# A change to a kernel

A Trainium2 kernel in raw Bass. Each change is traced through the code before it is run; then its result is given, and at the end why.

## The inputs

From the reference program:

~~~python
D_MODEL = 1024
BATCH = 1
SEQ = 256
DEPTH = 2
N_META = 16
BLOCK = 128
PAD = BLOCK - N_META
MLA_HEADS = 8
MLA_NOPE = 64
MLA_ROPE = 32
MLA_QK = MLA_NOPE + MLA_ROPE
MLA_V = 64
Q_LORA = 384
KV_LORA = 256
ROPE_BASE = 10000.0
FOX_HEADS = 8
FOX_DIM = 64
CONV_WIDTH = 3
D_FF = 4 * D_MODEL
EPS = 1e-6
NEG = -1e30
N_EVEN = (DEPTH + 1) // 2
N_ODD = DEPTH // 2
ATTN_SPLITS = (Q_LORA, KV_LORA, MLA_ROPE, FOX_HEADS * FOX_DIM, FOX_HEADS * FOX_DIM, FOX_HEADS * FOX_DIM, FOX_HEADS)
ATTN_IN = Q_LORA + KV_LORA + MLA_ROPE + 3 * FOX_HEADS * FOX_DIM + FOX_HEADS
MIX_OUT = MLA_HEADS * MLA_V + FOX_HEADS * FOX_DIM
N_MIXERS = 2
N_ATTN_LAYERS = (DEPTH + 1) // 2
N_MLSTM_LAYERS = DEPTH // 2
DA_HEADS = 8
DA_HEAD_DIM = 64
DA_V_DIM = 2 * DA_HEAD_DIM
DA_PROJ = 3 * DA_HEADS * 2 * DA_HEAD_DIM
Q_BLOCK = 128
REL_BUCKETS = 32
REL_MAX_DIST = 128
ML_HEADS = 4
ML_V_DIM = D_MODEL // ML_HEADS
ML_QK_DIM = ML_V_DIM // 2
ML_CHUNK = 64
CONV_WIDTH_2 = 4
D_FF_2 = 4 * D_MODEL
def setup_inputs(seed=0):
    out = dict(first_inputs(seed))
    for name, value in second_inputs(seed + 1).items():
        if name != "x":
            out[name + "_2"] = value
    return out
def setup_inputs(seed=0):
    import zlib
    import numpy as np
    out = dict(_drawn_inputs(seed))
    spreads = {}
    factors = {'g_mix': 3.331,
     'g_mlp': 3.057,
     'g_cq': 8.0,
     'g_ckv': 8.0,
     'g_q_mla': 8.0,
     'g_k_mla': 8.0,
     'g_q_fox': 8.0,
     'g_k_fox': 8.0,
     'b_forget': 64.0,
     'attn_lambda_q1_2': 200.0,
     'attn_lambda_k1_2': 3.395,
     'attn_lambda_q2_2': 23.208,
     'mlstm_norm_2': 13.216,
     'mlstm_b_i_2': 200.0,
     'mlstm_conv_b_2': 200.0,
     'mlstm_head_norm_2': 128.321,
     'rel_bias_2': 4.664,
     'attn_norm_2': 8.0,
     'attn_lambda_k2_2': 8.0,
     'attn_subln_2': 8.0,
     'mlp_norm_2': 8.0,
     'mlstm_conv_w_2': 4.613}
    for name, (base, spread) in spreads.items():
        noise = np.random.default_rng([zlib.crc32(name.encode()), seed]).standard_normal(out[name].shape)
        drawn = base * np.exp(spread * noise) if base else spread * noise
        out[name] = __import__('jax').numpy.asarray(drawn.astype(out[name].dtype))
    for name, factor in factors.items():
        out[name] = (out[name] * factor).astype(out[name].dtype)
    return out
~~~

## The kernel

This version passes the check below. Parts that the changes do not touch are left out, as marked.

~~~python
from contextlib import ExitStack
import concourse.bass as bass
from concourse import mybir
F32 = mybir.dt.float32
F32R = mybir.dt.float32r
ALU = mybir.AluOpType
ACT = mybir.ActivationFunctionType
P = 128
D = 1024
KB = D // P
N_META, SEQ = 16, 256
T = N_META + SEQ
HALO = N_META - 2
# ... lines 14 to 21 left out
HEADS = 8
# ... lines 23 to 25 left out
FOX = 64
# ... lines 27 to 29 left out
S = SEQ
# ... lines 31 to 37 left out
RING = 4
PSR = 4
# ... lines 40 to 70 left out
def plan():
# ... lines 72 to 84 left out
    add("a_of", "half", KB // 2, 2)
    add("a_om", "half", KB // 2, 2)
# ... lines 87 to 92 left out
    add("d_in", "std", 16, 2)
    add("d_v", "tok", 8, 2)
    add("d_out", "std", KB, 2)
# ... lines 96 to 116 left out
def build(nc, d, out):
    blocks, base = plan()
    n_blocks = len(blocks)
    B = {k: v[0] for k, v in base.items()}
# ... lines 121 to 124 left out
    counts = [("a_in", 19), ("a_uk", 16), ("a_of", 8), ("a_om", 8), ("up0", 32), ("dn0", 8), ("c_in", 24),
              ("c_out", 8), ("up1", 32), ("dn1", 8), ("d_in", 24), ("d_out", 8), ("up2", 32), ("dn2", 8),
# ... lines 127 to 133 left out
    FULL, HALOED, LAST = (0, T), (HALO, T - HALO), (N_META, S)
# ... lines 135 to 137 left out
    MLP = [HALOED, LAST, LAST, LAST]
    UPW = [d["w_mlp_up"][0], d["w_mlp_up"][1], d["mlp_w1_2"][0], d["mlp_w1_2"][1]]
    DNW = [d["w_mlp_down"][0], d["w_mlp_down"][1], d["mlp_w2_2"][0], d["mlp_w2_2"][1]]
    with ExitStack() as ctx:
# ... lines 142 to 147 left out
        PS = ctx.enter_context(nc.psum_tensor("PS", [P, 8, 512], F32))
# ... lines 149 to 228 left out
        w_hi, w_lo, w_used, psum_read = Z["w_hi"], Z["w_lo"], Z["w_used"], Z["psum_read"]
# ... lines 230 to 232 left out
        def raw_view(b):
# ... lines 234 to 241 left out
            if kind == "half":
# ... lines 243 to 248 left out
        def part_view(buf, b):
# ... lines 250 to 257 left out
            if kind in ("half", "tok"):
# ... lines 259 to 262 left out
        def half_view(view, half):
            n = view.shape[1] // 2
            return view[:, half * n:half * n + n]
# ... lines 266 to 278 left out
            return buf[:, i * S + m * w:i * S + (m + 1) * w]
        def d_tile_t(n, k=None):
            i = n % TS
            base = (n // TS * 3 + i) * P
            return d_pT[:, base:base + P * (i + 1)] if k is None else d_pT[:, base + k * P:base + (k + 1) * P]
        def d_score_bank(n):
            return 7 if n < 12 and n % 2 else 5
        def zb(buf, n):
            return buf[:, bass.ds(n * S, S)]
        def gain(n, k):
            which, col = GAIN[n]
            return (vec_a if which == "a" else vec_b)[:, bass.ds(k + col, 1)]
        def va(name, k=0, lo=0, hi=P):
            return vec_a[lo:hi, row_a[name] + k:row_a[name] + k + 1]
        def vb(name, k=0, lo=0, hi=P):
            return vec_b[lo:hi, row_b[name] + k:row_b[name] + k + 1]
        def f32(ap):
            return ap.bitcast(F32)
        def kpn(w):
# ... lines 298 to 304 stand in the diff
                return o + 2
            return (o + 1) % PSR if o < A_LEAD or o >= O["a_om"] else (o + 1) % 2
        def x_bank(k):
            return (k + 1) % 8
        N_A = 2 * HEADS * NT
        N_D = HEADS * TS
        M_BLOCKS = 3 * KB + 1
        M_TAIL = 3
        WARM = 24
        M_GATE = 4
        M_LAST = 22
        M_Z = (0, 1, 4, 5, None, 16, 17, 2, 3, 6, 7, 18, 19, 8, 9, 20, 21, 10, 11, 22, 23, 12, 13, 14, 15)
        QK_AT = (0, 2, 3, 1, 7, 9, 8, 10)
        QK_POOL = (2, 4, 7)
        QK_DVE = (0, 1, 3, 5, 6)
        CONV_AT = (0, 2, 8, 12, 14)
        QK_LOG = (2, 4, 8, 10, 13, 14, 16, 17)
        O_AT = (13, 14, 17, 18, 21)
        V_LAST = (6, 12, 16, 20)
        ROW_AT = (10, 13, 16, 19)
        S_AT = (11, 14, 17, 20)
        D_AT = (13, 16, 19, 22)
# ... lines 327 to 330 left out
        A_LEAD = 13
# ... lines 332 to 337 left out
        USED = {2 * j - 25: j for j in range(13, 19)} | {14 + 2 * u: 19 + u for u in range(HEADS)} | {32 + 4 * u: 27 + u for u in range(4)}
# ... lines 339 to 342 left out
        D_V_AT = (17, 19, 21, 23)
# ... lines 344 to 346 left out
        D_STEPS = 3 * KB
        D_T_BANK = 3
# ... lines 349 to 365 left out
        def o_bank(c, a):
            return (O["up3"] + FB - 4 + 2 * c + a + 1) % PSR
# ... lines 368 to 374 left out
        def _(sp):
# ... lines 376 to 401 left out
            half = HEADS * FOX // 2
# ... lines 403 to 405 left out
            linear("a_rest", wa, [fv, fq + half, fk + half, fv + half, 4 * P, 2 * P, 0])
# ... lines 407 to 409 left out
            for stage, rows in (("a_of", slice(KB // 2, KB)), ("a_om", slice(0, KB // 2))):
# ... lines 411 to 416 left out
            linear("d_in", d["attn_w_in_2"][0], [third * D + 2 * P * p for third, p in D_COLS])
            linear("d_out", d["attn_w_out_2"][0], range(0, D, 2 * P))
# ... lines 419 to 432 left out
        def _(act):
            A = nc.scalar.activation
            def split_hi(b, i=0, per=8):
                if b >= n_blocks:
                    return
                g = blocks[b][1]
                act.wait_ge(raw_ready[g % RAW], i * (16 * (per // 2 // RAW)) + 16 * (g // RAW + 1))
                if b >= RING:
                    act.wait_ge(w_used, i * per + (b - RING + 1))
                A(part_view(whi, b), raw_view(b), ACT.Copy).then_inc(w_hi, 1)
            def split_hi_half(b, half):
                if half == 0:
# ... lines 445 to 447 left out
                ins = A(half_view(part_view(whi, b), half), half_view(raw_view(b), half), ACT.Copy)
                if half:
# ... lines 450 to 461 left out
            def square(n, k, tok):
                act.wait_ge(Z["acc_ready"], 9 * n + k)
                A(sq[:, k % 2, 0:tok[1]], at(h, k, tok), ACT.Square).then_inc(Z["sq_ready"], 1)
# ... lines 465 to 475 left out
            def out_proj(stage, n, tok):
                for j in range(KB):
                    if j < KB - 1:
                        split_hi(B[stage] + j + RING)
                    residual(n, j, tok, (psum_read, O[stage] + j + 1))
                split_hi(B[stage] + KB - 1 + RING)
            def mlp(m, tok):
                up, dn, c0 = f"up{m}", f"dn{m}", FB * m
                def up_blocks(i):
                    for j in range(8):
                        if m:
                            split_hi(B[up] + j + RING + (8 * i if isinstance(i, int) else 0), 0 if isinstance(i, int) else i, 8)
# ... lines 488 to 491 left out
                        else:
# ... lines 493 to 496 left out
                            split_hi(B[up] + j + RING + (8 * i if isinstance(i, int) else 0), 0 if isinstance(i, int) else i, 8)
# ... lines 498 to 503 left out
                if m == 3:
                    for j in range(FB):
                        split_hi(B[dn] + j + RING)
# ... lines 507 to 510 left out
                with act.Fori(0, 2) as i:
                    for j in range(16):
                        if j < 15:
                            split_hi(B[dn] + j + RING, i, 16)
# ... lines 515 to 517 left out
                    split_hi(B[dn] + 15 + RING, i, 16)
# ... lines 519 to 543 left out
            split_hi(0)
            split_hi(1)
            for k in range(KB // 2, KB):
                x_high(k)
            split_hi(2)
            for k in range(KB // 2):
                x_square(k)
            split_hi(3)
            for k in range(KB // 2, KB):
                x_square(k)
            for b in (4, 5):
                split_hi(b)
# ... lines 556 to 596 left out
            for j in range(A_LEAD):
# ... lines 598 to 602 left out
                if j >= 2:
                    split_hi(B["a_in"] + j + RING)
# ... lines 605 to 618 left out
            for n in range(-1, N_A + 3):
# ... lines 620 to 632 left out
                for half in range(2):
                    if n - 1 - half in USED:
                        split_hi_half(USED[n - 1 - half] + RING, half)
                j = 12 + n // 2
                if 2 <= n <= 12 and n % 2 == 0:
                    act.wait_ge(psum_read, j + 1)
                    if j in LATENT:
                        c = LATENT[j]
                        g = va("g_cq", c) if c < CQB else va("g_ckv", c - CQB)
                        A(at(ch, c, FULL), a_z(z_in(j))[:, 0:T], ACT.Copy, scale=g).then_inc(Z["c_hi"], 1)
                        act.wait_ge(Z["rel_out"], 16)
                        A(LATENT_SQ[c], a_z(z_in(j))[:, 0:T], ACT.Square).then_inc(Z["c_sq"], 1)
                    else:
                        A(kpe[NOPE:QK, 2, :], kpe[NOPE:QK, 0, :], ACT.Square).then_inc(Z["c_sq"], 1)
                if n == 10:
                    act.wait_ge(Z["c_row"], 2)
                    A(lnv[:, :], rstd2[:, :], ACT.Ln).then_inc(Z["c_ln"], 1)
                    act.wait_ge(Z["c_ln"], 1)
                    A(lnv[:, :], lnv[:, :], ACT.Exp, scale=-0.5).then_inc(Z["c_ln"], 1)
# ... lines 652 to 664 stand in the diff
            norm(2, HALOED)
            for j in range(3 * KB):
                f = j % KB
                split_hi(B["c_in"] + j + RING)
                if KB <= j < 2 * KB:
                    act.wait_ge(psum_read, O["c_in"] + j + 1)
                    A(cy[:, f, :], gg[:, f, 0:S], ACT.Copy, scale=va("conv_w", f)).then_inc(Z["cc_w0"], 1)
                if j >= 2 * KB:
                    act.wait_ge(Z["cs_ready"], f + 1)
                    A(at(yh, f, LAST), cs[:, f % 2, :], ACT.Copy).then_inc(Z["y_hi"], 1)
            out_proj("c_out", 3, LAST)
            mlp(1, LAST)
            act.wait_ge(w_used, B["d_in"])
            act.wait_ge(Z["rel_spread"], 16)
            act.dma_start(dbias[:, :, :], bass.AP(rel_many.tensor, P - 1, [[HEADS * 3 * P - 1, P], [3 * P, HEADS], [1, S]]))\
                .then_inc(Z["bias_in"], 16)
            norm(4, LAST)
            def d_exp(n):
                act.wait_ge(Z["d_max"], n + 1)
# ... lines 684 to 693 left out
            def d_prob_t(n):
                w = P * (n % TS + 1)
                act.wait_ge(Z["d_t"], n + 1)
                A(d_tile_t(n), PS[:, D_T_BANK, 0:w], ACT.Copy).then_inc(Z["d_pt"], 1)
# ... lines 698 to 707 left out
                act.wait_ge(Z["d_ln"], hd + 1)
                A(d_rs[:, hd % 2, :], d_rs[:, hd % 2, :], ACT.Exp, scale=-0.5).then_inc(Z["d_rs"], 1)
            def d_rstd_last():
                act.wait_ge(Z["d_ss"], HEADS - 1)
                act.wait_ge(Z["d_res"], HEADS - 2)
                A(d_rs[:, :, :], PS[:, MISC, :].rearrange("p (a s) -> p a s", a=2), ACT.Ln, bias=lam[:, 7:8], scale=1.0 / P)\
                    .then_inc(Z["d_ln"], 1)
                act.wait_ge(Z["d_ln"], HEADS - 1)
                A(d_rs[:, :, :], d_rs[:, :, :], ACT.Exp, scale=-0.5).then_inc(Z["d_rs"], 1)
            def d_y_hi(hd):
                act.wait_ge(Z["d_res"], hd + 1)
                A(at(yh, hd, LAST), d_o[:, hd % 2, :], ACT.Copy).then_inc(Z["y_hi"], 1)
            for s in range(D_STEPS):
                for n in tiles_at(D_S_AT, s - 4):
                    d_prob_t(n)
                for hd in tiles_at(D_H_AT, s - 1):
                    d_square(hd)
                for hd in tiles_at(D_H_AT, s - 2):
# ... lines 726 to 732 stand in the diff
                    which, hd = D_QK[z]
                    if which == "q":
                        A(zb(dqh, hd), d_z(z), ACT.Copy).then_inc(Z["d_hi"], 1)
                    else:
                        if hd >= D_KEYS:
# ... lines 738 to 743 stand in the diff
                    d_weigh(n)
            d_prob_t(15)
            d_square(5)
            d_rstd(4)
            d_y_hi(3)
            d_square(6)
# ... lines 750 to 757 stand in the diff
            out_proj("d_out", 5, LAST)
            mlp(2, LAST)
            norm(6, LAST)
            def log_sum(t, x, done, n):
                A(t, x, ACT.Abs).then_inc(done, 1)
                act.wait_ge(done, n + 1)
                A(t, t, ACT.Exp, scale=-1.0).then_inc(done, 1)
                act.wait_ge(done, n + 2)
                A(t, t, ACT.Ln, bias=1.0).then_inc(done, 1)
            def gate_exp(f):
                act.wait_ge(Z["ms_arg"], f + 1)
                A(zb(og, f), zb(og, f), ACT.Exp).then_inc(Z["ms_done"], 1)
            def gate_log(f, j):
                act.wait_ge(psum_read, m_reads(j))
                if f >= 2:
                    act.wait_ge(Z["ms_arg"], f - 1)
                log_sum(act_r[:, f % 2, 0:S], zb(og, f), Z["ms_log"], 3 * f)
            def m_y_hi(hd):
# ... lines 776 to 805 left out
            def m_rstd(hd):
                r = hd % 2
                act.wait_ge(Z["m_ss"], hd + 1)
                A(m_rs[:, r, :], PS[:, MISC, S:2 * S], ACT.Ln, bias=eps[:, 0:1], scale=1.0 / ML_V).then_inc(Z["m_ln"], 1)
                act.wait_ge(Z["m_ln"], hd + 1)
                A(m_rs[:, r, :], m_rs[:, r, :], ACT.Exp, scale=-0.5).then_inc(Z["m_rs"], 1)
# ... lines 812 to 826 left out
                A(zb(mqk, f), zb(mz, f), ACT.Identity, bias=vb("mlstm_conv_b_2", f), scale=vb("mlstm_conv_w_2", 3 * KB + f))\
                    .then_inc(Z["mq_first"], 1)
            for j in range(M_LAST):
                if j - 1 in V_LAST:
                    m_read_values(V_LAST.index(j - 1))
                if j == M_GATE + 4:
                    act.wait_ge(Z["mg_rows"], 1)
                    act.dma_start(row_dram, mgate[:, 7:10:2, :]).then_inc(Z["row_out"], 16)
                if j == M_GATE + 5:
                    act.wait_ge(Z["row_out"], 16)
                    act.dma_start(m_row[:, 0, :, :], bass.AP(row_dram.tensor, 0, [[0, P], [S, 2], [1, S]])).then_inc(Z["row_in"], 16)
                    act.dma_start(m_row[:, 1:, :, :], bass.AP(row_dram.tensor, 2 * S, [[0, P], [2 * S, ML_HEADS - 1], [S, 2], [1, S]]))\
                        .then_inc(Z["rows_in"], 16)
                if j - 1 in D_AT:
                    m_den_log(D_AT.index(j - 1))
                if j == M_GATE + 2:
                    act.wait_ge(psum_read, m_reads(M_GATE))
                    A(mgate[:, 2, :], mgate[:, 1, :], ACT.Abs, bias=vb("mlstm_b_f_2", 0, 0, ML_HEADS)).then_inc(Z["mg_ln"], 1)
                    act.wait_ge(Z["mg_ln"], 1)
# ... lines 846 to 855 stand in the diff
                if j - 1 in D_AT:
                    m_square(D_AT.index(j - 1))
                if j in CONV_AT:
                    conv_first(QK_DVE[CONV_AT.index(j)])
                if j - 2 in QK_LOG:
                    qk_exp(QK_LOG.index(j - 2))
                if j - 1 in G_AT:
                    m_y_hi(G_AT.index(j - 1))
                if j in QK_LOG:
                    qk_log(QK_LOG.index(j))
                if j - 1 in L_AT:
                    gate_exp(L_AT.index(j - 1))
                if j in L_AT:
                    gate_log(L_AT.index(j), O_AT[L_AT.index(j)])
            split_hi(B["m_in"] + 22 + RING)
            gate_exp(4)
            gate_log(5, 22)
            m_den_log(3)
            gate_exp(5)
            m_den_exp(3)
            m_square(3)
            split_hi(B["m_in"] + 23 + RING)
            m_y_hi(2)
            gate_log(6, 23)
            m_rstd(3)
# ... lines 881 to 883 left out
            split_hi(B["m_in"] + 24 + RING)
# ... lines 885 to 903 left out
        def _(dve):
# ... lines 905 to 926 left out
            def split_lo(b, i=0, per=8):
                if b >= n_blocks:
                    return
                dve.wait_ge(w_hi, i * per + (b + 1))
                V.tensor_tensor(part_view(wlo, b), raw_view(b), f32(part_view(whi, b)), ALU.subtract).then_inc(w_lo, 1)
            def split_lo_half(b, half):
                dve.wait_ge(w_hi, b + 1)
                ins = V.tensor_tensor(half_view(part_view(wlo, b), half), half_view(raw_view(b), half),
                                      f32(half_view(part_view(whi, b), half)), ALU.subtract)
                if half:
                    ins.then_inc(w_lo, 1)
            def low_part(n, k, tok, i=0):
                kk = i * 4 + k
                dve.wait_ge(Z["x_hi"], i * 4 + (8 * n + k + 1))
                stt(at(xl, kk, tok), at(h, kk, tok), gain(n, kk), f32(at(xh, kk, tok)), ALU.mult, ALU.subtract)\
                    .then_inc(Z["x_ready"], 1)
            def halves(o, bk):
                return V.tensor_reduce(o, PS[:, bk, :].rearrange("p (a t) -> p t a", a=2), mybir.AxisListType.X, ALU.add)
            def out_proj(stage, n, tok):
                for j in range(KB):
                    dve.wait_ge(w_used, B[stage] + j + 1)
                    if n == 1:
                        V.tensor_tensor(at(h, j, tok), PS[:, bank(stage, j), 0:tok[1]], at(h, j, tok), ALU.add).then_inc(psum_read, 1)
                    else:
                        b = bank(stage, j)
# ... lines 952 to 961 stand in the diff
                    def hid_low(j):
                        dve.wait_ge(Z["hid_hi"], i * 8 + (c0 + j + 1))
                        dve.wait_ge(Z["hid_sq"], i * 8 + (2 + c0 + j + 1))
                        V.tensor_tensor(hid(hl, i * 8 + j, tok[1]), act_s[:, j % 2, 0:tok[1]],
                                        f32(hid(hh, i * 8 + j, tok[1])), ALU.subtract).then_inc(Z["hid_ready"], 1)
                    for j in range(8):
                        if m:
                            dve.wait_ge(w_used, i * 8 + (B[up] + j + 1))
                            if m > 1 or j > 1:
                                dve.wait_ge(Z["relu_done"], i * 8 + (c0 - FB + j - 1))
                            halves(tmp[:, j % 2, 0:S], bank(up, j)).then_inc(psum_read, 1)
                            if j:
                                hid_low(j - 1)
                        split_lo(B[up] + j + RING + (8 * i if isinstance(i, int) else 0), 0 if isinstance(i, int) else i, 8)
                        if not m or j == 7:
                            hid_low(j)
                with dve.Fori(0, FB // 8 - (m == 3)) as i:
                    up_blocks(i)
# ... lines 980 to 982 left out
                if m == 3:
                    for j in range(FB):
                        split_lo(B[dn] + j + RING)
# ... lines 986 to 1004 left out
                with dve.Fori(0, 2) as i:
                    for j in range(16):
# ... lines 1007 to 1020 left out
                        if j % 8 < 6:
                            split_lo(B[dn] + j + RING, i, 16)
                        else:
                            low_part(2 * m + 2, o, tok, i)
                        if j % 8 == 7:
                            split_lo(B[dn] + j - 1 + RING, i, 16)
                            split_lo(B[dn] + j + RING, i, 16)
# ... lines 1028 to 1066 left out
            split_lo(0)
            x_copy(1)
            split_lo(1)
# ... lines 1070 to 1072 left out
            split_lo(2)
            for k in range(3, KB):
                x_copy(k)
            for b in (3, 4, 5):
                split_lo(b)
# ... lines 1078 to 1090 left out
            def fox_norm(u):
# ... lines 1092 to 1094 left out
                for e in range(2):
                    half = slice(FOX * e, FOX * e + FOX)
                    ins = stt((aq, ak)[k][0:FOX, 2 * a + e, :], z[half, 0:T], gqs[half, 2 * k:2 * k + 1], ars[half, u % 4, :],
# ... lines 1098 to 1146 left out
            for j in range(A_LEAD):
# ... lines 1148 to 1151 left out
                if 2 <= j < A_LEAD - 1:
                    split_lo(B["a_in"] + j + RING)
# ... lines 1154 to 1189 left out
            def add_out(stage, q, n_half):
                if q % 2:
                    dve.wait_ge(w_used, B[stage] + q // 2 + 1)
                else:
                    dve.wait_ge(Z["a_half"], n_half + q // 2 + 1)
                V.tensor_tensor(at(h, q, HALOED), PS[:, a_bank(O[stage] + q), 0:HALOED[1]], at(h, q, HALOED), ALU.add)\
                    .then_inc(psum_read, 1)
            swap = [(p + ROPE // 2) % ROPE for p in range(ROPE)]
            k0, k1 = kpe[NOPE:QK, 0, :], kpe[NOPE:QK, 1, :]
            sums = PS[:, MISC, 0:T]
            s_kv, r_kv, t = rstd2[NOPE:P, :], lnv[NOPE:P, :], gkv[NOPE:P, :]
            for n in range(-1, N_A + 3):
                v = n - 14
                if 2 <= n < 12 and n % 2 == 0:
                    a_read(12 + n // 2)
                if n == -1:
                    a_max(1)
                elif 0 < n < N_A - 1:
                    a_max(n + 1)
                if n == 12:
# ... lines 1210 to 1215 stand in the diff
                    mla_read(v)
                if n == 11:
                    dve.wait_ge(Z["c_ln"], 2)
                    step(mul(s_kv, s_kv, r_kv))
                    step(mul(t, s_kv, r_kv))
                if n == 13:
                    step(mul(t, t, r_kv))
                if n in (1, 2, 3):
                    fox_norm(4 + n)
                if n == 5:
                    step(V.tensor_scalar(k1, k0, va("g_k_mla", 0, NOPE, QK), None, ALU.mult))
                if n == 6:
                    step(V.stream_shuffle(kpe[QK:P, 1, :], k1, swap))
                    dve.wait_ge(Z["c_sum"], 1)
                    V.tensor_scalar(kpe[NOPE:NOPE + 1, 2, :], sums[NOPE:NOPE + 1, :], QK * EPS, None, ALU.add).then_inc(Z["c_row"], 1)
                if n == 7:
                    step(mul(k0, kpe[QK:P, 1, :], rope[QK:P, :]))
                if n == 8:
# ... lines 1234 to 1240 stand in the diff
                if n == 10:
                    dve.wait_ge(Z["c_sum"], 2)
                    step(V.tensor_scalar(rstd2[:, :], sums, 1.0 / KV_LORA, EPS, ALU.mult, ALU.add))
                    dve.wait_ge(Z["c_row"], 1)
                    both_rows = [x.unsqueeze(1).broadcast_to((1, 2, T)) for x in (kpe[NOPE:NOPE + 1, 2, :], rstd2[NOPE:NOPE + 1, :])]
                    mul(asq[NOPE:NOPE + 1, 2:4, :], *both_rows).then_inc(Z["c_row"], 1)
                if n == 13:
                    mul(k0, k1, rstd2[NOPE:QK, :])
                    step(mul(kpe[QK:P, 0, :], k1, rstd2[NOPE:QK, :]))
                if 0 <= n - 17 < N_MLA:
                    mla_norm(n - 17)
                if n >= NT and n % NT == 0:
                    a_scale(n // NT - 1)
                if n == 12:
                    step(V.tensor_scalar(t, t, -0.5, 1.5, ALU.mult, ALU.add))
                    mul(s_kv, s_kv, t)
                if 12 + n // 2 in LATENT and 2 <= n <= 12 and n % 2 == 0:
                    latent_low(12 + n // 2)
                if n >= 8 and (n - 8) % (2 * NT) == 0:
                    p = (n - 8) // (2 * NT)
                    bl = (p + 4) % 8
                    dve.wait_ge(Z["y_hi"], p + 1)
                    V.tensor_tensor(at(yl, bl, FULL), PS[:, SIDE, 0:T], f32(at(yh, bl, FULL)), ALU.subtract).then_inc(Z["y_ready"], 1)
# ... lines 1264 to 1270 stand in the diff
                add_out("a_om", q, n_half)
            low_part(1, 0, HALOED)
            low_part(1, 1, HALOED)
            split_lo(B["a_om"] + RING)
            add_out("a_om", 4, n_half)
            low_part(1, 2, HALOED)
            low_part(1, 3, HALOED)
            for q in (5, 6):
                add_out("a_om", q, n_half)
                low_part(1, q - 1, HALOED)
            split_lo(B["a_om"] + 1 + RING)
            add_out("a_om", 7, n_half)
            for q in (6, 7):
                low_part(1, q, HALOED)
            for b in (2, 3):
                split_lo(B["a_om"] + b + RING)
            mlp(0, HALOED)
            wide = HALOED[1]
            norm(2, HALOED, True)
            for j in range(3 * KB):
                f, bk = j % KB, bank("c_in", j)
                dve.wait_ge(w_used, B["c_in"] + j + 1)
                if j < KB:
                    mul(cg[:, f, :], PS[:, bk, 0:wide], rstd2[:, 0:wide]).then_inc(psum_read, 1)
                    split_lo(B["c_in"] + j + RING)
                elif j < 2 * KB:
# ... lines 1297 to 1299 left out
                    split_lo(B["c_in"] + j + RING)
# ... lines 1301 to 1303 left out
                else:
# ... lines 1305 to 1310 left out
                    split_lo(B["c_in"] + j + RING)
# ... lines 1312 to 1326 left out
            dve.wait_ge(w_used, B["d_in"])
# ... lines 1328 to 1354 left out
                    .then_inc(Z["d_res"], 1)
            def d_y_low(hd):
                dve.wait_ge(Z["y_hi"], 16 + hd + 1)
                V.tensor_tensor(at(yl, hd, LAST), d_o[:, hd % 2, :], f32(at(yh, hd, LAST)), ALU.subtract).then_inc(Z["y_ready"], 1)
            def d_read_values(p):
                dve.wait_ge(w_used, B["d_in"] + D_V_AT[p] + 1)
                if p == 0:
                    dve.wait_ge(Z["d_rtok"], 1)
                for a in range(TS):
                    V.tensor_scalar(dvt[:, a, p * 2 * P:(p + 1) * 2 * P], PS[:, bank("d_in", D_V_AT[p] - 1 + a), 0:S], d_rt[:, a:a + 1],
                                    None, ALU.mult).then_inc(psum_read, 1)
            def d_lows(z):
                which, hd = D_QK[z]
                if which == "q":
                    q = slice((hd - 1) * S, (hd + 1) * S)
                    V.tensor_tensor(dql[:, q].rearrange("p (f s) -> p f s", f=2), d_zs(z)[:, :, :],
                                    f32(dqh[:, q]).rearrange("p (f s) -> p f s", f=2), ALU.subtract).then_inc(Z["d_lo"], 2)
                else:
                    k = hd % D_KEYS
# ... lines 1374 to 1380 stand in the diff
                    d_prob(n)
                for n in tiles_at(D_S_AT, s - 1):
                    dve.wait_ge(Z["bias_in"], 16)
                    d_max(n)
                for n in tiles_at(D_S_AT, s - 2):
                    d_ratio(n)
                for hd in tiles_at(D_H_AT, s - 2):
                    d_scale(hd)
                for hd in tiles_at(D_H_AT, s - 3):
                    d_y_low(hd)
                for z in tiles_at(D_QK_AT, s):
                    if z >= 4:
                        dve.wait_ge(Z["d_lo"], z - 3)
                    dve.wait_ge(w_used, B["d_in"] + s + 1)
# ... lines 1395 to 1406 stand in the diff
            d_y_low(4)
            d_scale(6)
            d_y_low(5)
            d_scale(7)
            d_y_low(6)
            d_y_low(7)
            split_lo(B["d_in"] + D_STEPS - 1 + RING)
            out_proj("d_out", 5, LAST)
            mlp(2, LAST)
            norm(6, LAST)
            dve.wait_ge(w_used, B["m_in"])
            def m_args(hd):
                if hd == 0:
                    dve.wait_ge(Z["row_in"], 16)
                    dve.wait_ge(Z["m_causal"], 2)
                else:
                    dve.wait_ge(Z["rows_in"], 16)
                for j in range(TS):
                    stt(m_e[:, hd % 2, j, j * P:S], m_row[:, hd, 1, j * P:S], m_u[:, j, hd:hd + 1], m_cut[:, 0:S - j * P], ALU.add, ALU.min)\
# ... lines 1426 to 1488 left out
            def conv_rest(u):
# ... lines 1490 to 1494 left out
                for back in (1, 2, 3):
                    ins = stt(acc_f[:, back:], z_f[:, 0:S - back], vb("mlstm_conv_w_2", (3 - back) * KB + f), acc_f[:, back:],
                              ALU.mult, ALU.add)
                    if back < 3:
# ... lines 1499 to 1501 left out
            for j in range(M_LAST):
# ... lines 1503 to 1510 left out
                if j - 1 in D_AT:
                    m_divide(D_AT.index(j - 1))
                if j - 3 in D_AT:
                    m_scale(D_AT.index(j - 3))
# ... lines 1515 to 1525 left out
                split_lo(B["m_in"] + j + RING)
# ... lines 1527 to 1537 left out
            split_lo(B["m_in"] + 22 + RING)
# ... lines 1539 to 1542 left out
            split_lo(B["m_in"] + 23 + RING)
# ... lines 1544 to 1550 left out
            split_lo(B["m_in"] + 24 + RING)
# ... lines 1552 to 1569 left out
        def _(pool):
            Gp = nc.gpsimd
            def sums(n, count, loop=False):
# ... lines 1573 to 1575 left out
                def add(k, i=0):
                    if n in (3, 5, 7) and k < KB - 1:
                        pool.wait_ge(w_used, B[("c_out", "d_out", "m_out")[n // 2 - 1]] + k + 2)
# ... lines 1579 to 1628 left out
            sums(1, HALOED[1])
            squares(0, HALOED[1])
            sums(2, HALOED[1], True)
# ... lines 1632 to 1634 left out
            for m in (1, 2, 3):
# ... lines 1636 to 1639 left out
                if m == 1:
                    pool.wait_ge(w_used, B["d_in"])
# ... lines 1642 to 1646 left out
                if m == 2:
                    def conv_pool(u):
# ... lines 1649 to 1654 left out
                        for back in (1, 2, 3):
                            term = mt1[:, f * S:(f + 1) * S - back]
                            pool.wait_ge(Z["mq_odd_step"], 6 * u + 2 * back - 1)
                            Gp.tensor_scalar(term, z_f[:, 0:S - back], vb("mlstm_conv_w_2", (3 - back) * KB + f), None, ALU.mult)\
                                .then_inc(Z["mq_odd_step"], 1)
                            pool.wait_ge(Z["mq_odd_step"], 6 * u + 2 * back)
                            Gp.tensor_tensor(acc_f[:, back:], acc_f[:, back:], term, ALU.add)\
                                .then_inc(Z["mq_odd_step" if back < 3 else "mq_conv_odd"], 1)
# ... lines 1663 to 1672 left out
                    silu_pool(0)
                    silu_pool(1)
                    conv_pool(1)
                    silu_pool(2)
                    silu_pool(3)
                    conv_pool(2)
                    for c in range(4, KB):
                        silu_pool(c)
        @block.tensor
        def _(pe):
            mm = nc.tensor.matmul
            def product(b, k, cols, xs_hi, xs_lo, dst, first, last):
                whi_b, wlo_b = cols(whi[b % RING], k), cols(wlo[b % RING], k)
                mm(dst, whi_b, xs_hi, start=first, stop=False)
                mm(dst, whi_b, xs_lo, start=False, stop=False)
                return mm(dst, wlo_b, xs_hi, start=False, stop=last)
            def paired(b, k, xs_hi, xs_both, dst, first, last):
                mm(dst.rearrange("p (a t) -> p a t", a=2), std_cols(whi[b % RING], k), xs_both, start=first, stop=False)
                return mm(dst[:, S:2 * S], std_cols(wlo[b % RING], k), xs_hi, start=False, stop=last)
# ... lines 1692 to 1698 stand in the diff
                        hd = (V_LAST.index(j) if j in V_LAST else V_LAST.index(j + 1))
                        pe.wait_ge(Z["m_vread"], TS * hd + 1 + (j in V_LAST))
                    else:
                        pe.wait_ge(psum_read, m_reads(j))
                elif O[stage] + o >= back:
                    pe.wait_ge(psum_read, i + (O[stage] + o - back + 1))
            def linear(stage, j, xhi, xlo, tok, ready=None, i=0, o=None, pair=False):
                b = B[stage] + j
                o = j if o is None else o
                free_bank(stage, o, i)
                pe.wait_ge(w_lo, i + (b + 1))
                order = [k for k, _ in ready[1]] if ready else range(KB)
                for n, k in enumerate(order):
                    if ready:
                        pe.wait_ge(ready[0], ready[1][n][1])
                    if pair:
                        last = paired(b, k, at(xhi, k, tok), both(xhi, k, tok), PS[:, bank(stage, o), :], n == 0, n == KB - 1)
                    else:
# ... lines 1717 to 1797 left out
            def a_free(o):
                back = PSR if o < A_LEAD or o >= O["a_om"] + 4 else 2
# ... lines 1800 to 1802 left out
                if 2 <= o - O["a_om"] < 4:
                    pe.wait_ge(Z["a_max"], N_A - 3 + o - O["a_om"])
                elif o >= back:
                    pe.wait_ge(psum_read, o - back + 1)
# ... lines 1807 to 1825 left out
            def a_part(stage, q, ks):
# ... lines 1827 to 1830 left out
                for k in ks:
                    pe.wait_ge(Z["y_ready"], k + 1 + (4 if stage == "a_om" else 0))
                    kk = k + (0 if stage == "a_om" else 4)
                    last = product(b, k, half_cols(q), at(yh, kk, HALOED), at(yl, kk, HALOED), PS[:, a_bank(o), 0:HALOED[1]],
# ... lines 1835 to 1946 left out
            for n in range(N_A + 2):
# ... lines 1948 to 1978 left out
                elif 45 <= n < 47:
                    a_part("a_om", n - 45, range(2))
                elif n == 47:
                    a_part("a_om", 0, range(2, 3))
                    a_part("a_om", 1, range(2, 3))
                elif n > 47:
                    a_part("a_om", n - 46, range(3))
            for q in range(4):
                a_part("a_om", q, range(3, 4))
            for q in range(4, KB):
                a_part("a_om", q, range(4))
            mlp(0, HALOED)
            for j in range(3 * KB):
                linear("c_in", j, xh, xl, HALOED if j < 2 * KB else LAST, x_blocks(2) if j == 0 else None, pair=j >= 2 * KB)
                if j == 1:
                    norm(2, HALOED[1])
            out_proj("c_out", 1, LAST)
            mlp(1, LAST)
            def d_values_in(j):
                b = B["d_in"] + j
                half = 0 if j + 1 in D_V_AT else 1
                pe.wait_ge(w_lo, b + 1)
                for a in range(TS):
                    rows = (N_META + a * P, P)
                    dst = PS[:, bank("d_in", j - half + a), 0:S]
                    if half == 0:
                        free_bank("d_in", j + a)
                    for kk in range(KB // 2):
                        k = half * (KB // 2) + kk
# ... lines 2008 to 2013 left out
            def d_rstd_tokens():
                pe.wait_ge(psum_read, O["d_in"] + 1)
# ... lines 2016 to 2033 left out
            def d_transpose(n):
# ... lines 2035 to 2037 left out
                for k in range(n % TS + 1):
                    last = nc.tensor.transpose(PS[:, D_T_BANK, k * P:(k + 1) * P], d_a[:, n % 2, k * P:(k + 1) * P], ident[:, :])
                last.then_inc(Z["d_t"], 1)
            def d_output(n):
                hd, i = n // TS, n % TS
                pe.wait_ge(Z["d_pt"], n + 1)
                if i == 0:
                    pe.wait_ge(psum_read, O["d_in"] + D_V_AT[hd // 2] + 1)
# ... lines 2046 to 2067 left out
                pe.wait_ge(Z["d_osq"], HEADS)
                pe.wait_ge(Z["d_ln"], HEADS - 2)
                mm(PS[:, MISC, :].rearrange("p (a s) -> p a s", a=2), ones[:, :], d_sq[:, :, :], start=True, stop=True).then_inc(Z["d_ss"], 1)
            def d_out(j, ks):
                b = B["d_out"] + j
                if ks[0] == 0:
                    free_bank("d_out", j)
                    pe.wait_ge(w_lo, b + 1)
                    if j == 3:
                        pe.wait_ge(Z["d_res"], HEADS)
                for k in ks:
                    pe.wait_ge(Z["y_ready"], 16 + k + 1)
                    last = paired(b, k, at(yh, k, LAST), both(yh, k, LAST), PS[:, bank("d_out", j), :], k == 0, k == KB - 1)
                if ks[-1] == KB - 1:
                    last.then_inc(w_used, 1)
            linear_first("d_in", xh, xl, LAST, x_blocks(4))
            norm(4, S)
            for s in range(2, D_STEPS):
                if s in D_QK_AT:
# ... lines 2087 to 2093 stand in the diff
                for n in tiles_at(D_O_AT, s):
                    d_output(n)
                for n in tiles_at(D_S_AT, s):
                    d_scores(n)
                for hd in tiles_at(D_H_AT, s - 1):
                    d_squares(hd)
                if s < D_STEPS - 1:
                    for n in tiles_at(D_S_AT, s - 3):
                        d_transpose(n)
# ... lines 2103 to 2111 stand in the diff
                for j in range(2):
                    d_out(j, range(k, k + 1))
            for j in range(2, KB):
                d_out(j, range(KB))
            mlp(2, LAST)
            def m_values_in(j):
                b = B["m_in"] + j
                half = int(j in V_LAST)
                pe.wait_ge(w_lo, b + 1)
                for a in range(TS):
                    rows = (N_META + a * P, P)
                    dst = PS[:, bank("m_in", j - half + a), 0:ML_V]
                    if half == 0:
                        free_bank("m_in", j + a)
                    for kk in range(KB // 2):
                        k = half * (KB // 2) + kk
                        first, final = k == 0, k == KB - 1
                        w_h, w_l = (w[b % RING][:, kk * 2 * P:(kk + 1) * 2 * P] for w in (whi, wlo))
                        mm(dst, at(xh, k, rows), w_h, start=first, stop=False)
# ... lines 2131 to 2182 left out
            for j in range(2, M_BLOCKS):
# ... lines 2184 to 2196 left out
                if j - 2 in D_AT:
                    m_squares(D_AT.index(j - 2))
                if j in D_AT:
                    m_sums(D_AT.index(j))
# ... lines 2201 to 2273 left out
~~~

## The check

Each version is built for the chip and then run in the instruction-level simulator with its race detector on. The run must end, and the outputs must be finite and agree with the reference within bounds. A version can fail by a data race, a semaphore race, a deadlock, NaN or inf, wrong values, a read of memory that it has not written, or a refusal by the build. The simulator fills memory that was never written with NaN and refuses most reads of bytes that still belong to an earlier tile. The race detector takes semaphore waits and drains, with what follows from them, as order. Queue order serves between TensorE's matmuls and transposes, except in the row-tile case below; on another engine it does not order a compute instruction's write after an earlier compute instruction's read, whatever the distance. It also counts as data races, when nothing orders them, two engines on one PSUM bank and 32-partition quadrant, reads included; two matmuls from different row tiles of one tiling mode into one bank and quadrant; and two Pool instructions in which different Q7 cores both read or both write the same 16 partitions, the cores being counted from each operand's start partition. A wait on an engine's compute instruction covers its earlier compute instructions. Most reads of SBUF or PSUM bytes last written under another tensor's name are refused, padding included.

## Change 1, to the kernel above

~~~diff
--- before.py
+++ after.py
@@ -298,7 +298,7 @@
             return w.rearrange("(k p) n -> p k n", p=P)
         def bank(stage, o):
             if stage == "d_in":
-                return o % 3
+                return D_T_BANK if o == 3 else o % 3
             return (O[stage] + o + 1) % PSR
         def a_bank(o):
             if o in (4, 5):
@@ -652,13 +652,15 @@
                 if 0 <= n - 16 < N_MLA:
                     head_rstd(HEADS + n - 16)
             for q in range(KB):
+                if q in (2, 5):
+                    split_hi(B["a_om"] + q // 4 + RING)
                 residual(1, q, HALOED, (psum_read, O["a_om"] + q + 1), squared=q < 4)
-                if q in (1, 5):
-                    split_hi(B["a_om"] + q // 4 + RING)
             split_hi(B["a_om"] + 2 + RING)
-            for q in range(4, KB):
+            for q in range(4, 6):
                 square(1, q, HALOED)
             split_hi(B["a_om"] + 3 + RING)
+            for q in range(6, KB):
+                square(1, q, HALOED)
             mlp(0, MLP[0])
             act.wait_ge(Z["rel_out"], 16)
             act.dma_start(rel_many, bass.AP(rel_dram.tensor, 0, [[0, P], [1, HEADS * 3 * P]])).then_inc(Z["rel_spread"], 16)
@@ -726,7 +728,7 @@
                     d_rstd(hd)
                 for hd in tiles_at(D_H_AT, s - 3):
                     d_y_hi(hd)
-                if s < D_STEPS - 1:
+                if s < D_STEPS - 1 and s != 4:
                     split_hi(B["d_in"] + s + RING)
                 for z in tiles_at(D_QK_AT, s - 1):
                     act.wait_ge(psum_read, O["d_in"] + s)
@@ -738,6 +740,8 @@
                             act.wait_ge(Z["d_s"], TS * (hd - D_KEYS + 1))
                         A(dkh[0:DV, hd % D_KEYS, 0, :], d_z(z)[0:DV, :], ACT.Copy)
                         A(dkh[DV:P, hd % D_KEYS, 1, :], d_z(z)[DV:P, :], ACT.Copy).then_inc(Z["d_hi"], 1)
+                if s == 4:
+                    split_hi(B["d_in"] + s + RING)
                 for n in tiles_at(D_S_AT, s - 1):
                     d_exp(n)
                 for n in tiles_at(D_S_AT, s - 2):
@@ -750,8 +754,8 @@
             d_square(7)
             d_rstd(5)
             d_y_hi(4)
+            d_rstd_last()
             d_y_hi(5)
-            d_rstd_last()
             d_y_hi(6)
             d_y_hi(7)
             split_hi(B["d_in"] + D_STEPS - 1 + RING)
@@ -846,10 +850,12 @@
                     A(mgate[:, 2, :], mgate[:, 2, :], ACT.Exp, scale=-1.0).then_inc(Z["mg_ln"], 1)
                     act.wait_ge(Z["mg_ln"], 2)
                     A(mgate[:, 2, :], mgate[:, 2, :], ACT.Ln, bias=1.0).then_inc(Z["mg_ln"], 1)
+                if j - 2 == D_AT[0]:
+                    m_rstd(0)
                 split_hi(B["m_in"] + j + RING)
                 if j - 1 in D_AT:
                     m_den_exp(D_AT.index(j - 1))
-                if j - 2 in D_AT:
+                if j - 2 in D_AT[1:]:
                     m_rstd(D_AT.index(j - 2))
                 if j - 1 in ROW_AT:
                     m_weights(ROW_AT.index(j - 1))
@@ -952,10 +958,11 @@
                         V.tensor_tensor(tmp[:, j % 2, 0:S], PS[:, b, 0:S], at(h, j, tok), ALU.add).then_inc(Z["out_half"], 1)
                         dve.wait_ge(Z["out_half"], KB * (n // 2 - 1) + j + 1)
                         V.tensor_tensor(at(h, j, tok), PS[:, b, S:2 * S], tmp[:, j % 2, 0:S], ALU.add).then_inc(psum_read, 1)
-                    if j < KB - 1:
+                    if j < KB - 2:
                         split_lo(B[stage] + j + RING)
                     low_part(n, j, tok)
-                split_lo(B[stage] + KB - 1 + RING)
+                for b in (KB - 2, KB - 1):
+                    split_lo(B[stage] + b + RING)
             def mlp(m, tok):
                 up, dn, c0 = f"up{m}", f"dn{m}", FB * m
                 def up_blocks(i):
@@ -1210,6 +1217,9 @@
                     a_read(18)
                 if 0 <= n < N_A:
                     a_turn(n)
+                for half in range(2):
+                    if n - 3 - half in USED and n - 3 - half >= 32:
+                        split_lo_half(USED[n - 3 - half] + RING, half)
                 if n == 0:
                     split_lo(B["a_in"] + A_LEAD - 1 + RING)
                 if 0 <= v < N_MLA:
@@ -1234,7 +1244,7 @@
                     step(mul(k1, k1, rope[NOPE:QK, :]))
                 if n == 9:
                     step(V.tensor_tensor(k1, k1, k0, ALU.add))
-                if n == 14:
+                if n == 15:
                     dve.wait_ge(Z["c_sum"], 3)
                     V.tensor_scalar(asq[QK:QK + 1, 0:2, :], sums[QK:QK + 1, :].unsqueeze(1).broadcast_to((1, 2, T)),
                                     EPS * QK / Q_LORA, EPS * EPS * QK, ALU.mult, ALU.add).then_inc(Z["c_row"], 1)
@@ -1264,7 +1274,7 @@
                 if n >= 31 and n % 2 and n < 31 + 2 * KB:
                     add_out("a_of", (n - 31) // 2, N_MLA // 2)
                 for half in range(2):
-                    if n - 2 - half in USED:
+                    if n - 2 - half in USED and n - 2 - half < 32:
                         split_lo_half(USED[n - 2 - half] + RING, half)
             n_half = N_MLA // 2 + KB // 2
             for q in range(4):
@@ -1374,7 +1384,7 @@
                     V.tensor_tensor(dkl[0:DV, k, 0, :], d_z(z)[0:DV, :], f32(dkh[0:DV, k, 0, :]), ALU.subtract)
                     V.tensor_tensor(dkl[DV:P, k, 1, :], d_z(z)[DV:P, :], f32(dkh[DV:P, k, 1, :]), ALU.subtract).then_inc(Z["d_lo"], 1)
             for s in range(D_STEPS):
-                if s == 3:
+                if s == 5:
                     dve.wait_ge(Z["d_rt"], 1)
                     V.tensor_copy(d_rt[:, :], PS[:, MISC, 0:TS]).then_inc(Z["d_rtok"], 1)
                 for n in tiles_at(D_S_AT, s - 3):
@@ -1395,12 +1405,14 @@
                     mul(d_z(z), PS[:, bank("d_in", s), 0:S], rstd[:, 0:S]).then_inc(psum_read, 1)
                 for p in tiles_at(D_V_AT, s):
                     d_read_values(p)
-                if s < D_STEPS - 1:
+                if s < D_STEPS - 1 and s != 4:
                     split_lo(B["d_in"] + s + RING)
                 for z in tiles_at(D_QK_AT, s - 1):
                     if z % 4:
                         dve.wait_ge(Z["d_hi"], z + 1)
                         d_lows(z)
+                if s == 4:
+                    split_lo(B["d_in"] + s + RING)
             d_scale(4)
             d_y_low(3)
             d_scale(5)
@@ -1692,7 +1704,7 @@
             def std_cols(buf, k):
                 return std(buf[:, :])[:, k, :]
             def free_bank(stage, o, i=0):
-                back = 3 if stage == "d_in" or stage == "d_out" and o < 3 else PSR
+                back = 3 if stage == "d_in" and o != 3 or stage == "d_out" and o < 3 else PSR
                 if stage == "m_in" and o >= PSR:
                     j = o - PSR
                     if j in V_LAST or j + 1 in V_LAST:
@@ -2087,7 +2099,7 @@
                     linear("d_in", s, xh, xl, LAST)
                 else:
                     d_values_in(s)
-                if s == 2:
+                if s == 3:
                     d_rstd_tokens()
                 if s == D_STEPS - 1:
                     d_transpose(N_D - 1)
@@ -2103,9 +2115,9 @@
             for n in range(12, N_D):
                 d_output(n)
             d_squares(5)
-            for j in range(2):
-                d_out(j, range(3))
+            d_out(0, range(3))
             d_squares_last()
+            d_out(1, range(3))
             for j in range(2):
                 d_out(j, range(3, 4))
             for k in range(4, KB):
~~~

### Trace

1. Hunks, in order.
- `bank`: d_in output 3 moves from PSUM bank 0 to bank 3 (`D_T_BANK`).
- ACT a_om: the q=5 split goes before residual 5; squares 6 and 7 follow the last split.
- ACT d_in, s=4: `split_hi` follows the z=3 copies.
- ACT tail: `d_rstd_last` goes before `d_y_hi(5)`.
- ACT m_in: `m_rstd(0)` goes before `split_hi` at j=15.
- DVE `out_proj`: split 6 goes after low part 7.
- DVE attention: `split_lo_half` for keys 32 and up moves from the end of iteration key+2 to after `a_turn` in key+3.
- DVE: the asq row (c_row 3) moves from n=14 to n=15.
- DVE d_in: the d_rt copy moves from s=3 to s=5; `split_lo` at s=4 follows `d_lows`.
- `free_bank`: d_in o=3 gets back=4.
- PE: `d_rstd_tokens` moves from s=2 to s=3; `d_out(1, range(3))` follows `d_squares_last`.

2. Is bank 3 free when PE writes output 3? The wait is psum_read >= O+3-4+1 = O, with O = O["d_in"]. That counts every read of the earlier stages, so any bank 3 content of dn1 has been read. The reader of output 3 is `mul(d_z(z), PS[:, bank("d_in", s), 0:S], ...)`, which uses the same function, so it follows to bank 3.

3. Neighbours in the rotation. Output 4 is in bank 1 and waits for O+2 (output 1 read). Output 5 is in bank 2 and waits for O+3. Output 6 is in bank 0 and waits for O+4, more than output 0 needs. Values use outputs 16 and up, e.g. j=16 in banks 1 and 2, waiting for O+14 and O+15; the special case never reaches them.

4. Could a transpose overwrite or collide with bank 3 while DVE still reads output 3? `d_transpose(n)` reads `d_a`, made by DVE `d_prob(n)` at three steps after its D_S_AT step. The scores need q and k from D_QK blocks, so `d_prob(0)` stands after DVE's mul at s=3. A wait on the DVE product covers that earlier read. The wait line itself (2035 to 2037) is left out, but it is unchanged. ACT's read by `d_prob_t` comes after d_t, later again.

5. d_rt path. PE issues `linear` for s=3, then `d_rstd_tokens`, which waits psum_read >= O+1 and writes MISC. DVE waits `Z["d_rt"]` at the head of s=5. PE needs only psum_read O for block 3 and block 3's w_lo, split before the d_in loop. No cycle forms. The next MISC writer is `d_squares`, which depends on `d_output`; that waits for psum_read O+18, after `d_read_values(0)` at DVE s=17, far past the s=5 read. The reader of d_rt waits d_rtok at s=17, so the value exists.

6. s=4 splits. ACT waits psum_read O+4, copies z=3 and raises d_hi, then splits block 8. DVE at s=4 waits w_used for block 4, whose low split was at s=0. It multiplies, waits d_hi >= 4, does `d_lows(3)`, then waits w_hi for block 8. ACT's copy needs only DVE's s=3 read, and PE needs block 8 only at s=8. The w_hi and w_lo counts keep block order.

7. Does the ACT tail close a cycle? `d_rstd_last` waits d_ss 7 and d_res 6. d_res 6 is `d_scale(5)`, behind `d_y_low(3)`, which needs y_hi 20 from `d_y_hi(3)`, already issued. d_ss 7 needs `d_squares_last`: d_osq 8 and d_ln 6, both raised by earlier ACT work. Ahead of it PE has `d_out(0, range(3))`, with y_ready up to 19, from head 2. `d_out(1)` behind it gates nothing there. The d_rs slot 1 overwrite is covered by d_res 6. For d_o slot 0, `d_scale(6)` follows `d_y_low(4)`, which waited y_hi 21. For slot 1, `d_scale(7)` follows `d_y_low(5)`, which waits y_hi 22. Both ACT reads are covered.

8. DVE `out_proj`. Split 6 is for block 10 from the stage start, i.e. block 2 of the next stage. `low_part(7)` waits for x_hi from ACT's residual 7, which waits psum_read for output 7. DVE makes that read on w_used of block 7. None of these needs next-stage block 2. ACT's split 7 needs w_used and raw data of what should be the same pair, not w_lo of split 6. The order 6, 7 is kept.

9. ACT a_om. At q=2 the place is unchanged in effect. At q=5 the split waits w_used of a_om block 1, which PE finishes with q=3. DVE's add 5 does not wait on it, and its `split_lo` of that block comes later. Square 6 needs acc_ready 15 from Pool, which is independent of the splits; PE's next blocks get w_hi no later.

10. `split_lo_half`. Key 32 runs at n=35 and 36, key 44 at n=47 and 48; the loop reaches n=50, so none is dropped. ACT's halves are at n=33, 34 and 45, 46. Key 28 keeps n=30, 31, so w_lo stays ordered. Blocks are 31 to 34 if a_uk has eight blocks (two outputs each). PE reads block 31 at n=45 and block 32 at n=48. Block 34 serves q=6, 7, after PE's loop. `a_turn(47)` ahead of the last halves therefore does not depend on them.

11. `m_rstd(0)`, j=15. It waits m_ss 1, from PE's `m_squares(0)` in PE iteration 15. Its input is `m_square(0)` from ACT j=14. PE needs w_lo up to block 15, split at j=11, while the postponed split is block 19. m_den_exp does nothing at j=15. No cycle is visible.

12. Asq row, n=15. Now `a_turn(15)`, `a_max(16)` and `mla_read(1)` stand before the third c_row increment. Could PE wait c_row 3 ahead of work those three need? Head sums serve ACT's `head_rstd(8)` at n=16 and `mla_norm(0)` at n=17. Their squared input comes from ACT's `mla_square(0)` at n=14, so a sum placed at PE n=16 leaves room. The PE lines are left out, so this closes only on consumer positions. MISC is still read before c_row 3, and PE's wait, if kept, also covers the moved write.

13. Weighing. No printed line yields a race, a stale read or a wrong value, and no operand shape or engine changes. The riskiest new access is bank 3 for d_in output 3, closed by back=PSR giving psum_read >= O, and by `d_prob` standing after the read. The open risk is a deadlock at the n=15 row. The forecast is a pass.

Verdict before the run: it passes the check (chance of passing: 77 in 100).

### Result

The version passed the check. It also gave the right result on a Trainium2 chip.

## Why change 1 passed

A near version failed with a data race:

~~~text
PsumBankConflict: PSUM bank conflict (core 0): DVE READ(PS) and the earlier PE WRITE(PS) both use PSUM bank 3, partitions 0-31, and nothing orders them: the earlier instruction is PE instruction #4365 and engine DVE is only synchronized with PE instructions through #4353.
Prior Instruction I-11937 :  PE Matmult out=[dt.float32@PS_set+1536:[[4096, 128], [1, 256]]] in=[dt.float32r@x2_set+1648:[[4352, 128], [1, 256]], dt.float32r@wlo3_set+384:[[1024, 128], [1, 128]]] start_tensor_calc=False stop_tensor_calc=False tile_size=(128, 128) tile_position=(0, 0) 
[cut]
~~~

From that version to this one:

~~~diff
--- before.py
+++ after.py
@@ -299,5 +299,5 @@
         def bank(stage, o):
             if stage == "d_in":
-                return o % 3 if o else D_T_BANK
+                return D_T_BANK if o == 3 else o % 3
             return (O[stage] + o + 1) % PSR
         def a_bank(o):
~~~

The easiest place to break is the start of d_in, where banks change hands from dn1. Summing the printed `counts` gives O["d_in"] = 163. The last dn1 output is number 162, and `(O[stage] + o + 1) % PSR` puts it in bank 3.

The near version sent d_in output 0 to bank 3, while `back = 3` asks only for psum_read >= 163-3+1 = 161. The read of output 162 is the 163rd.

The message fits. PS_set+1536 is bank 3, and wlo3_set+384 is k=3 of a block in slot 3. PE #4365 is the twelfth instruction after #4353, as the fourth `product` of three matmuls would be. DVE is synchronized only through #4353, likely the last dn1 matmul. The reader is likely the DVE read of that dn1 output.

Here output 0 takes bank 0, whose last user was number 159. Its read is the 160th, below 161. Outputs 1 and 2 wait for 162 and 163 and need 161 and 162. Output 3 takes bank 3, and `stage == "d_in" and o != 3` gives it back = 4, so 163+3-4+1 = 163, exactly the last dn1 read.

That one bank × quadrant must not be used by two engines unordered is stated by the check and the PSUM page. The body of `linear_first` is left out, so its call of `free_bank` is likely.

The trace in hindsight. The forecast was right. Step 2 decided it: output 3 waits for psum_read >= O, which covers the dn1 output still in bank 3. Step 3 then kept the rest of the rotation. The trace gave no number for the last dn1 output's bank; the printed counts give 3.



Step 6 took z=3 at s=3, although the values of `D_QK_AT` are not printed. Step 10 assumed eight a_uk blocks. Step 12 rested on left-out PE lines. Step 4 left the d_transpose wait unseen. The passing run settles the deadlock doubt over the row at n=15 in the simulator, and the separately reported chip run gave the right result.

To carry over. When one output of a stage is moved to another PSUM bank, find the last earlier output in that bank, across the stage boundary too, and check that the moved output's semaphore wait counts its read.
